# A change to a kernel

A Trainium2 kernel in raw Bass. Each change is traced through the code before it is run; then its result is given, and at the end why.

## The inputs

From the reference program:

~~~python
D_MODEL = 1024
BATCH = 1
SEQ = 512
DEPTH = 1
DEC_BATCH = 8
DEC_SEQ = 8
PAST_LEN = 512
PAGE_SIZE = 128
NSA_HEADS = 8
NSA_KV_HEADS = 2
NSA_GROUP = NSA_HEADS // NSA_KV_HEADS
HEAD_DIM = 64
CMP_LEN = 32
CMP_STRIDE = 16
CMP_HIDDEN = 4 * HEAD_DIM
SEL_BLOCK = 64
SEL_TOP = 16
WINDOW = 512
WIN_Q_BLOCK = 128
SEL_Q_BLOCK = 64
DN_HEADS = 8
DN_HEAD_DIM = 64
CONV_W = 4
DN_CHUNK = 64
NUM_BUCKETS = 32
MAX_DISTANCE = 128
N_GROUPS = 4
EXPERTS_PER_GROUP = 8
N_EXPERTS = N_GROUPS * EXPERTS_PER_GROUP
TOP_K_IN_GROUP = 2
D_EXPERT = D_MODEL // 4
EPS = 1e-6
NEG_INF = -1e30
F32 = jnp.float32
NSA_Q_DIM = NSA_HEADS * HEAD_DIM
NSA_KV_DIM = NSA_KV_HEADS * HEAD_DIM
DN_DIM = DN_HEADS * DN_HEAD_DIM
DN_CONV_DIM = 3 * DN_DIM
MIX_WIDTH = NSA_Q_DIM + DN_DIM
IN_SPLITS = (NSA_Q_DIM, NSA_KV_DIM, NSA_KV_DIM, NSA_KV_DIM, NSA_KV_DIM, NSA_KV_DIM, NSA_KV_DIM,
             3 * NSA_HEADS, DN_CONV_DIM, DN_HEADS, DN_HEADS, DN_DIM)
IN_DIM = sum(IN_SPLITS)
~~~

The reference program's inputs, by name, type and shape:

~~~text
x_prompt: float32 [1, 512, 1024]
x_sample: float32 [8, 8, 1024]
cache_cmp_k: float32 [1, 40, 128, 2, 64]
cache_cmp_v: float32 [1, 40, 128, 2, 64]
cache_sel_k: float32 [1, 40, 128, 2, 64]
cache_sel_v: float32 [1, 40, 128, 2, 64]
cache_win_k: float32 [1, 8, 512, 2, 64]
cache_win_v: float32 [1, 8, 512, 2, 64]
state_delta: float32 [1, 8, 8, 64, 64]
state_conv: float32 [1, 8, 3, 1536]
page_table: int32 [8, 4]
c_prompt: float32 [1, 1024]
c_sample: float32 [8, 1024]
rel_bias: float32 [32, 8]
w_ada: float32 [1, 1024, 6144]
b_ada: float32 [1, 6144]
norm_mix_g: float32 [1, 1024]
norm_ffn_g: float32 [1, 1024]
w_in: float32 [1, 1024, 3368]
cmp_pos_k: float32 [1, 32, 64]
cmp_w1_k: float32 [1, 2048, 256]
cmp_w2_k: float32 [1, 256, 64]
cmp_pos_v: float32 [1, 32, 64]
cmp_w1_v: float32 [1, 2048, 256]
cmp_w2_v: float32 [1, 256, 64]
conv_w: float32 [1, 4, 1536]
dn_a_log: float32 [1, 8]
dn_dt_bias: float32 [1, 8]
dn_norm_g: float32 [1, 64]
w_out: float32 [1, 1024, 1024]
router_group_w: float32 [1, 1024, 4]
router_group_b: float32 [1, 4]
router_expert_w: float32 [1, 1024, 32]
router_expert_b: float32 [1, 32]
expert_w_gate: float32 [1, 32, 1024, 256]
expert_w_up: float32 [1, 32, 1024, 256]
expert_w_down: float32 [1, 32, 256, 1024]
final_norm_g: float32 [1024]
~~~

## The kernel

This version passes the check below. Parts that the changes do not touch are left out, as marked.

~~~python
from contextlib import ExitStack
import math
import numpy as np
import concourse.bass as bass
from concourse import mybir
F32 = mybir.dt.float32
I32 = mybir.dt.int32
ALU = mybir.AluOpType
ACT = mybir.ActivationFunctionType
AX = mybir.AxisListType.X
P = 128
D = 1024
KD = D // P
SEQ = 512
NB = 8
TS = 8
NTOK = SEQ + NB * TS
TILES = 5
PT = SEQ // P
# ... lines 20 to 26 left out
G = H // KV
# ... lines 28 to 38 left out
NE = 32
NG = 4
EPG = NE // NG
DE = D // 4
# ... lines 43 to 56 left out
ROWS = [P] * PT + [NB * TS]
# ... lines 58 to 70 left out
        self.eng, self.sem, self.n = eng, sem, 0
# ... lines 72 to 77 left out
def stage_modulation(nc, m, sb, sem, t):
# ... lines 79 to 84 left out
    GROUPS = 6 * D // 512
    with ExitStack() as ctx:
        crow = ctx.enter_context(nc.sbuf_tensor("crow", [NSEQ, D], F32))
        cT = ctx.enter_context(nc.sbuf_tensor("cT", [P, KD, NSEQ], F32))
        bada = ctx.enter_context(nc.sbuf_tensor("bada", [NSEQ, 6 * D], F32))
        modrows = ctx.enter_context(nc.sbuf_tensor("modrows", [NSEQ, 6 * D], F32))
        wada = ctx.enter_context(nc.sbuf_tensor("wada", [P, 4, KD, 512], F32))
        gains = ctx.enter_context(nc.sbuf_tensor("gains", [NSEQ, 2, D], F32))
# ... lines 93 to 114 left out
        def _(pool):
            link = Chain(pool, pchain)
            link(nc.gpsimd.memset(m.ident[:], 0.0))
            nc.gpsimd.affine_select(out=m.ident[:], in_=m.ident[:], compare_op=ALU.not_equal, fill=1.0, base=0,
                                    pattern=[[-1, P]], channel_multiplier=1).then_inc(ident_ok, 1)
            link(nc.gpsimd.memset(m.ones[:], 1.0))
            link(nc.gpsimd.affine_select(out=m.before[:], in_=m.ones[:], compare_op=ALU.is_gt, fill=0.0, base=0,
                                         pattern=[[1, P]], channel_multiplier=-1))
            link(nc.gpsimd.affine_select(out=m.seen[:], in_=m.ones[:, 0:1], compare_op=ALU.is_ge, fill=0.0, base=1 - CMP_LEN,
                                         pattern=[[0, 1]], channel_multiplier=1))
# ... lines 125 to 154 left out
        def _(dve):
# ... lines 156 to 159 left out
            for v in range(2):
                bias(nc.vector.memset(rrow[:, v, :], NEG))
                for b in range(BUCKETS):
# ... lines 163 to 165 left out
                    nc.vector.tensor_copy(rrow[:, v, a:z], rbT[:, b:b + 1].to_broadcast([H, z - a])).then_inc(rb_ok, 1)
# ... lines 167 to 180 left out
def spread_rows(eng, m, dst, first, n, done):
    eng.dma_start(dst[:, 0].rearrange("p a d -> p (a d)"), m.mod_dram.ap()[0, first * D:(first + n) * D].partition_broadcast(P)).then_inc(done, 16)
    for b in range(NB):
        eng.dma_start(dst[b * TS:(b + 1) * TS, 1].rearrange("p a d -> p (a d)"),
                      m.mod_dram.ap()[1 + b, first * D:(first + n) * D].partition_broadcast(TS)).then_inc(done, 16)
SPREAD_DMAS = 1 + NB
def stage_projection(nc, m, sb, sem, t, outs):
# ... lines 188 to 205 left out
    before = lambda n, e: sum(o == e for o in own[:n + 1])
    with ExitStack() as ctx:
        wring = ctx.enter_context(nc.sbuf_tensor("wring", [P, 3, KD, ZB], F32))
        ssq = ctx.enter_context(nc.sbuf_tensor("ssq", [P, 3, TILES], F32))
        hT = ctx.enter_context(nc.sbuf_tensor("hT", [P, KD, NTOK], F32))
        hist = ctx.enter_context(nc.sbuf_tensor("hist", [NB * (CW - 1), CONVD], F32))
        x = ctx.enter_context(nc.sbuf_tensor("x", [P, TILES, D], F32))
        mod = ctx.enter_context(nc.sbuf_tensor("mod01", [P, 2, 2, D], F32))
        zero = m.mixT[0:T, :, :].rearrange("p c n -> p (c n)")[:, 0:D]
        convw = ctx.enter_context(nc.sbuf_tensor("convw", [CW, CONVD], F32))
        block = ctx.enter_context(nc.Block())
        def evacuate(eng, n, copy, done):
# ... lines 218 to 220 left out
            if chan:
                if g == QG:
                    copy(m.qT[:, i, :], PS[:, b:b + 2, :].rearrange("p b n -> p (b n)")[:, 0:NTOK]).then_inc(done, 1)
# ... lines 224 to 228 left out
            else:
                r = ROWS[i]
# ... lines 231 to 236 left out
        def copy_hT(dve, i):
            r, b = ROWS[i], 2 * (i % 2)
# ... lines 239 to 260 left out
        def _(pool):
            link = Chain(pool, masks)
            link(nc.gpsimd.memset(zero, 0.0))
            xs = m.xs_dram.ap().rearrange("(j p) d -> j p d", p=T)
            for j in range(NT):
                pool.dma_start(xs[j], zero).then_inc(zeroed, 16)
            for i, c in enumerate((HD, TS)):
# ... lines 268 to 270 left out
                link(nc.gpsimd.affine_select(out=u, in_=u, compare_op=ALU.is_ge, fill=0.0, base=0,
                                             pattern=[[-c, nb], [0, c]], channel_multiplier=1))
                link(nc.gpsimd.affine_select(out=u, in_=u, compare_op=ALU.is_ge, fill=0.0, base=c - 1,
                                             pattern=[[c, nb], [0, c]], channel_multiplier=-1))
                link(nc.gpsimd.affine_select(out=m.upinc[:, i, :], in_=m.same[:, i, :], compare_op=ALU.is_ge,
                                             fill=0.0, base=0, pattern=[[1, P]], channel_multiplier=-1))
                link(nc.gpsimd.tensor_scalar(m.upneg[:, i, :], m.upinc[:, i, :], 1.0, 1e30, ALU.subtract, ALU.mult))
            for c in range(2):
                link(nc.gpsimd.tensor_copy(m.chunk[:, c, :].rearrange("p (a j) -> p a j", j=HD),
                                           m.same[:, 0, c * HD:(c + 1) * HD].unsqueeze(1).to_broadcast([P, 2, HD])))
            link(nc.gpsimd.tensor_copy(m.bmask[:, :], m.same[:, 1, 0:NB * TS:TS]))
            for l in range(6):
# ... lines 283 to 286 left out
                link(nc.gpsimd.affine_select(out=u, in_=u, compare_op=ALU.is_ge, fill=0.0, base=-w,
                                             pattern=[[-2 * w, nb], [-P, 2], [0, w]], channel_multiplier=1))
                link(nc.gpsimd.affine_select(out=u, in_=u, compare_op=ALU.is_ge, fill=0.0, base=2 * w - 1,
                                             pattern=[[2 * w, nb], [0, 2], [0, w]], channel_multiplier=-1))
            pool.wait_ge(zeroed, 16 * NT)
        @block.scalar
        def _(act):
            for i in range(TILES):
                r = ROWS[i]
# ... lines 296 to 298 left out
                nc.scalar.activation(ssq[0:r, 1, i:i + 1], ssq[0:r, 0, i:i + 1], ACT.Sqrt, scale=1.0 / D, bias=m.eps[0:r, 0:1]).then_inc(rt, 1)
# ... lines 300 to 317 left out
        def _(dve):
# ... lines 319 to 322 left out
            for i in range(TILES):
                r, v = ROWS[i], VAR[i]
# ... lines 325 to 343 left out
        def _(pe):
            for i in range(TILES):
                r, b = ROWS[i], 2 * (i % 2)
# ... lines 347 to 360 left out
            for n, (g, i) in enumerate(units):
# ... lines 362 to 367 left out
                for k in range(KD):
                    s = dict(start=(k == 0), stop=(k == KD - 1))
                    if chan:
                        lhs = wring[:, g % 3, k, i * P:(i + 1) * P]
                        nc.tensor.matmul(PS[:, b, :], lhs, hT[:, k, 0:SEQ], **s)
                        last = nc.tensor.matmul(PS[:, b + 1, 0:NB * TS], lhs, hT[:, k, SEQ:NTOK], **s)
                    else:
                        r = ROWS[i]
# ... lines 376 to 385 left out
def stage_conv(nc, m, sb, sem, t, outs):
    PS = m.PS
    conv_ok, silu_ok, sq_ok, ss_ps, ss_ok, rt_ok = sem("conv_ok"), sem("csilu_ok"), sem("csq_ok"), sem("ss_ps"), sem("ss_ok"), sem("crt_ok")
    y_ok, kv_ps, kv_ok, chain, chainp = sem("y_ok"), sem("kv_ps"), sem("kv_ok"), sem("c_chain"), sem("c_chainp")
# ... lines 390 to 394 left out
    with ExitStack() as ctx:
        acc = ctx.enter_context(nc.sbuf_tensor("acc", [P, 2, XW], F32))
        sq = ctx.enter_context(nc.sbuf_tensor("sq", [P, 2, NPAD], F32))
# ... lines 398 to 411 left out
        def _(act):
            for c in range(NC_):
                act.wait_ge(conv_ok, c + 1)
                nc.scalar.activation(m.yT[:, c, 0:SEQ], acc[:, c % 2, 0:SEQ], ACT.Silu).then_inc(silu_ok, 1)
                nc.scalar.activation(m.yT[:, c, SEQ:NTOK].rearrange("p (b j) -> p b j", j=TS),
# ... lines 417 to 433 left out
        def _(dve):
            link = Chain(dve, chain)
            link(nc.vector.memset(m.yT[:, :, NTOK:NPAD], 0.0))
# ... lines 437 to 480 left out
def stage_delta(nc, m, sb, sem, t, outs):
    PS = m.PS
    st_in, gates_a, gch = sem("st_in"), sem("gates_a"), sem("d_gch")
    chain, achain = sem("d_chain"), sem("d_achain")
# ... lines 485 to 492 left out
    with ExitStack() as ctx:
        def tb(name, shape):
            return ctx.enter_context(nc.sbuf_tensor(name, shape, F32))
# ... lines 496 to 503 left out
        dm, egb, bt, qk, T, Y, Pm = [tb("w_" + x, wide) for x in ("dm", "egb", "bt", "qk", "T", "Y", "Pm")]
        gu, bi = Pm, T
# ... lines 506 to 559 left out
        def _(dve):
            link = Chain(dve, chain)
# ... lines 562 to 564 left out
            link(V.tensor_tensor(sp_[:, :, :], al, dtrow[:, :].unsqueeze(1).to_broadcast([P, TILES, DNH]), ALU.add))
# ... lines 566 to 572 left out
            link(V.tensor_tensor(g[:, :, :], g[:, :, :], arow[:, :].unsqueeze(1).to_broadcast([P, TILES, DNH]), ALU.mult))
# ... lines 574 to 580 left out
            V.tensor_tensor(gbm[:, :, :], m.bmask[:, :].unsqueeze(2).to_broadcast([P, NB, DNH]),
                            g[:, PT, :].unsqueeze(1).to_broadcast([P, NB, DNH]), ALU.mult).then_inc(mask_ok, 1)
            dve.wait_ge(mask_ok, 1)
            for i in range(TILES):
# ... lines 585 to 605 left out
                bc = lambda a: a.unsqueeze(2).to_broadcast([P, DNH, HD])
# ... lines 607 to 615 left out
                link(V.tensor_copy(T[:, :, :].rearrange("p e (m n) -> p (e m) n", n=P), m.ident[:, :].unsqueeze(1).to_broadcast([P, DNH, P])))
                V.tensor_copy(Y[:, :, :].rearrange("p e (m n) -> p (e m) n", n=P), m.ident[:, :].unsqueeze(1).to_broadcast([P, DNH, P])).then_inc(ty_ok, 1)
                dve.wait_ge(qk_ps, i + 1)
                V.tensor_tensor(qk[:, :, :], PS[:, 0:2, :], dm[:, :, :], ALU.mult).then_inc(qk_ok, 1)
                for h2 in range(2):
                    dve.wait_ge(eg_ok, 3 * i + 3)
                    rows = slice(h2 * HD, (h2 + 1) * HD)
                    link(V.tensor_tensor(qgT[rows, :, :], m.yT[rows, 0:M4, i * P:(i + 1) * P], egb[rows, h2, :].rearrange("p (m n) -> p m n", n=P), ALU.mult))
# ... lines 624 to 626 left out
                for l in range(LEVELS[i]):
                    n = sum(LEVELS[:i]) + l
                    for e in range(2):
                        dve.wait_ge(lp_ps, 2 * n + e + 1)
                        V.tensor_tensor(Pm[:, e, :].rearrange("p (m n) -> p m n", n=P), PS[:, 2 + e, :].rearrange("p (m n) -> p m n", n=P),
                                        m.level[:, l, :].unsqueeze(1).to_broadcast([P, M4, P]), ALU.mult).then_inc(lp_ok, 1)
                    for e in range(2):
                        dve.wait_ge(lt_ps, 2 * n + e + 1)
                        V.tensor_tensor(T[:, e, :], T[:, e, :], PS[:, 4 + e, :], ALU.subtract)
# ... lines 636 to 646 left out
                if v == 0:
                    for c in range(2):
# ... lines 649 to 656 left out
                        for e in range(2):
                            rows = slice(e * HD, (e + 1) * HD)
                            dve.wait_ge(so_ps, n + 1)
                            link(V.tensor_tensor(S[rows], S[rows], egl[rows, c, e::2].unsqueeze(2).to_broadcast([HD, M4, HD]), ALU.mult))
# ... lines 661 to 667 left out
                else:
# ... lines 669 to 674 left out
                    V.tensor_tensor(vm[:, :, :], vf[:, :].unsqueeze(1).to_broadcast([P, NB, 512]),
                                    m.bmask[:, :].unsqueeze(2).to_broadcast([P, NB, 512]), ALU.mult).then_inc(vm_ok, 1)
                    dve.wait_ge(so_ps, 2 * PT + 1)
                    for e in range(2):
                        rows = slice(e * HD, (e + 1) * HD)
                        link(V.tensor_tensor(Ss[rows], Ss[rows], egls[rows, :, e::2].unsqueeze(3).to_broadcast([HD, NB, M4, HD]), ALU.mult))
# ... lines 681 to 699 left out
                link(V.tensor_tensor(o3, o3, grow[:, :].unsqueeze(1).to_broadcast([P, DNH, HD]), ALU.mult))
                V.tensor_tensor(o[:, :], o[:, :], dgs[:, :], ALU.mult).then_inc(o_fin, 1)
                dve.wait_ge(o_ps, i + 1)
                w = ROWS[i]
                V.tensor_copy(m.mixT[:, M4:2 * M4, i * P:i * P + w], PS[:, 0, :].rearrange("p (c n) -> p c n", n=P)[:, :, 0:w]).then_inc(o_T, 1)
        @block.tensor
        def _(pe):
# ... lines 707 to 709 left out
            for i in range(TILES):
# ... lines 711 to 747 left out
                for l in range(LEVELS[i]):
                    n = sum(LEVELS[:i]) + l
                    for e in range(2):
                        if l:
                            pe.wait_ge(lt_ok, 2 * n - 1 + e)
                        for mm in range(M4):
                            last = MM(PS[:, 2 + e, col(mm)], bt[:, e, col(mm)], T[:, e, col(mm)], start=True, stop=True)
# ... lines 755 to 822 left out
LP = CMP_LEN // 2
NPAIR = LS // 2
NCOL = NSEQ * NCMP
def load_pages(nc, eng, pt_sb, done, moves):
    with nc.Fori(0, NB, engines=[eng.engine]) as b:
        for pg in range(PAGES):
            page = eng.value_load(pt_sb[0:1, bass.ds(b * PAGES + pg, 1)], min_val=0, max_val=NPOOL - 1)
            for dst, src in moves(b, pg, page):
                eng.dma_start(dst, src).then_inc(done, 16)
def stage_compress(nc, m, sb, sem, t, outs):
    PS = m.PS
    pt_in, raw_in, new_in, w_in = sem("c_pt_in"), sem("c_raw_in"), sem("c_new_in"), sem("c_w_in")
    pos_ps, pos_ok, tr_ps, tr_a, tr_v = sem("pos_ps"), sem("pos_ok"), sem("tr_ps"), sem("tr_a"), sem("tr_v")
    hid_ps, hb_ok, hid_ok, out_ps, out_ok = sem("hid_ps"), sem("hb_ok"), sem("hid_ok"), sem("out_ps"), sem("out_ok")
    with ExitStack() as ctx:
        def tb(name, shape, dt=F32):
            return ctx.enter_context(nc.sbuf_tensor(name, shape, dt))
        pt = tb("pt", [1, NB * PAGES], I32)
# ... lines 841 to 848 left out
        pos = tb("cmp_pos", [LP, 2, P])
# ... lines 850 to 856 left out
        def _(sp):
            sp.dma_start(pt[:, :], t["page_table"].rearrange("b p -> (b p)").unsqueeze(0)).then_inc(pt_in, 16)
            for s in range(2):
                sp.dma_start(W1[s][:, :, :], t["cmp_w1_k" if s == 0 else "cmp_w1_v"][0].rearrange("(l p) n -> p l n", p=P)).then_inc(w_in, 16)
                sp.dma_start(pos[:, s, :], t["cmp_pos_k" if s == 0 else "cmp_pos_v"][0].rearrange("(l e) d -> l (e d)", e=2)).then_inc(w_in, 16)
# ... lines 862 to 866 left out
            def moves(b, pg, page):
                for s in range(2):
                    for v in range(KV):
                        src = pools[s][0, bass.ds(page, 1), :, v, :].rearrange("o (q e) d -> q (o e) d", e=2)
                        dst = raw[(pg % 2) * HD:(pg % 2 + 1) * HD, s, bass.ds(b * 2 + pg // 2, 1), v * P:(v + 1) * P]
# ... lines 872 to 895 left out
        def _(pe):
            MM = nc.tensor.matmul
            pe.wait_ge(w_in, 16 * 7)
            for s in range(2):
                last = nc.tensor.transpose(PS[:, 7, s * LP:(s + 1) * LP], pos[:, s, :], m.ident[0:LP, 0:LP])
            last.then_inc(pos_ps, 1)
            pe.wait_ge(pos_ok, 1)
# ... lines 903 to 963 left out
        def _(dve):
            dve.wait_ge(pos_ps, 1)
            nc.vector.tensor_copy(posT[:, :, :], PS[:, 7, 0:2 * LP].rearrange("p (s l) -> p s l", s=2)).then_inc(pos_ok, 1)
# ... lines 967 to 978 left out
def stage_keys(nc, m, sb, sem, t, outs):
# ... lines 980 to 982 left out
    with ExitStack() as ctx:
        pt = ctx.enter_context(nc.sbuf_tensor("pt2", [1, NB * PAGES], I32))
# ... lines 985 to 989 left out
        def _(sp):
            sp.dma_start(pt[:, :], t["page_table"].rearrange("b p -> (b p)").unsqueeze(0)).then_inc(pt_in, 16)
# ... lines 992 to 995 left out
            def moves(b, pg, page):
                for s in range(2):
                    dst = (kraw[:, 0] if s == 0 else m.V[:, 0])[:, bass.ds(b * PAGES + pg, 1), :].rearrange("p o n -> p (o n)")
                    yield dst, pools[s][0, bass.ds(page, 1)].rearrange("o p k d -> (o p) (k d)")
# ... lines 1000 to 1002 left out
            sp.dma_start(m.strip[:, :, :], bass.AP(m.rb_rep, RB_C - (SEQ - P), [[H * RB_W - 1, P], [RB_W, H], [1, STRIP]])).then_inc(bias_in, 16)
            for r in range(2):
                for v in range(2):
                    for h in range(H):
                        sp.dma_start(m.biasS[64 * r + TS * h:64 * r + TS * h + TS, v, :],
                                     bass.AP(m.rb_rep, v * P * H * RB_W + h * RB_W + RB_C - PAST, [[H * RB_W - 1, TS], [1, LS]])).then_inc(bias_in, 16)
# ... lines 1009 to 1046 left out
def stage_attention(nc, m, sb, sem, t, outs):
# ... lines 1048 to 1050 left out
    o_ps, o_ok, chain, pn_ok, ot_ps, ot_ok, gchain = [sem("a_" + x) for x in ("o_ps", "o_ok", "chain", "pn_ok", "ot_ps", "ot_ok", "gchain")]
# ... lines 1052 to 1065 left out
    with ExitStack() as ctx:
        def tb(name, shape):
            return ctx.enter_context(nc.sbuf_tensor(name, shape, F32))
# ... lines 1069 to 1123 left out
        def _(dve):
            V = nc.vector
            link = Chain(dve, chain)
            link(V.memset(Qs[:, :, :], 0.0))
            for v in range(KV):
                rows = slice(v * HD, (v + 1) * HD)
                for r in range(2):
                    base = r * 64 + v * G * TS
                    src = m.qT[rows, :, SEQ:].rearrange("p g (q r t) -> p r q g t", r=2, t=TS)[:, r]
                    for q in range(NB // 2):
                        last = V.tensor_copy(Qs[rows, 2 * q + r, base:base + G * TS].rearrange("p (g t) -> p g t", g=G), src[:, q])
# ... lines 1135 to 1179 left out
            def outputs(u):
                kind, br, a, i = units[u]
                if kind == "p":
# ... lines 1183 to 1191 left out
                    bc = gr[:, :].unsqueeze(2).to_broadcast([P, G, HD])
# ... lines 1193 to 1233 left out
        def _(pe):
# ... lines 1235 to 1257 left out
            def turn(u):
# ... lines 1259 to 1299 left out
                kind, br, a, i = units[u]
                if kind == "p" and br == WIN and a == KV - 1:
                    pe.wait_ge(o_ok, i + 1)
                    for c in range(4):
                        last = nc.tensor.transpose(PS[:, 7 - u % 2, c * P:(c + 1) * P], o[:, i % 2, c * P:(c + 1) * P], m.ident[:, :])
                    last.then_inc(ot_ps, 1)
                    pe.wait_ge(ot_ok, i + 1)
                if kind == "s" and br == WIN:
                    pe.wait_ge(o_ok, PT + a + 1)
                    for r in range(2):
                        last = nc.tensor.transpose(PS[:, 7 - a % 2, r * 64:(r + 1) * 64], oS[:, r, :, :].rearrange("p u d -> p (u d)"), m.ident[0:64, 0:64])
                    last.then_inc(ot_ps, 1)
                    pe.wait_ge(ot_ok, PT + a + 1)
            for u in range(len(units) + 1):
                if u < len(units):
                    scores(u)
                if u:
                    turn(u - 1)
                    values(u - 1)
                    finish(u - 1)
T = 64
# ... lines 1321 to 1338 stand in the diff
        ssq = tb("ssq_r", [P, 3, TILES])
        lg = tb("lg", [P, TILES, NG + NE])
# ... lines 1341 to 1348 stand in the diff
        oh8 = tb("oh8", [P, 2, TILES, EPG])
        p12 = tb("p12", [P, 2, TILES])
        E = tb("E", [P, 2, TILES, NE])
        C = tb("C", [P, TILES, NE])
        tmp = tb("tmp_r", [P, TILES, NE])
        big = tb("big", [P, NE, KMAX])
# ... lines 1355 to 1362 stand in the diff
            for half in range(2):
                sp.dma_start(wo[:, :, half * 512:(half + 1) * 512], t["w_out"][0].rearrange("(c p) n -> p c n", p=P)[:, :, half * 512:(half + 1) * 512]).then_inc(w_in, 16)
            for i in range(PT):
                sp.dma_start(m.x2[:, i, :], t["x_prompt"][0, i * P:(i + 1) * P, :]).then_inc(x_in, 16)
            sp.dma_start(m.x2[0:NB * TS, PT, :], t["x_sample"].rearrange("b j d -> (b j) d")).then_inc(x_in, 16)
            spread_rows(sp, m, mod, 2, 3, mod_in)
            sp.dma_start(rw[:, :, 0:NG], t["router_group_w"][0].rearrange("(k p) n -> p k n", p=P)).then_inc(r_in, 16)
            sp.dma_start(rw[:, :, NG:], t["router_expert_w"][0].rearrange("(k p) n -> p k n", p=P)).then_inc(r_in, 16)
            sp.dma_start(rb[:, 0:NG], t["router_group_b"][0].partition_broadcast(P)).then_inc(r_in, 16)
            sp.dma_start(rb[:, NG:], t["router_expert_b"][0].partition_broadcast(P)).then_inc(r_in, 16)
        @block.gpsimd
        def _(pool):
            link = Chain(pool, pch)
            link(nc.gpsimd.iota(it[:, :], pattern=[[-1, NE]], base=NE, channel_multiplier=0))
# ... lines 1377 to 1391 stand in the diff
            pe.wait_ge(w_in, 32)
            for i in range(TILES + 1):
                if i < TILES:
                    r, b = ROWS[i], 2 * (i % 2)
                    if i >= 2:
                        pe.wait_ge(x2_ok, i - 1)
                    for half in range(2):
                        for c in range(8):
                            last = MM(PS[0:r, b + half, :], m.mixT[:, c, i * P:i * P + r], wo[:, c, half * 512:(half + 1) * 512], start=(c == 0), stop=(c == 7))
                    last.then_inc(y_ps, 1)
                if i:
                    j = i - 1
                    r = ROWS[j]
                    pe.wait_ge(h_ok, j + 1)
                    if j:
                        pe.wait_ge(hT_ok, j)
                    for k in range(KD):
                        last = nc.tensor.transpose(PS[:, 4 + k // 4, (k % 4) * P:(k % 4) * P + r], h2[0:r, j, k * P:(k + 1) * P], m.ident[0:r, 0:r])
                    last.then_inc(hT_ps, 1)
                    pe.wait_ge(hT_ok, j + 1)
                    if j == 0:
                        pe.wait_ge(r_in, 64)
                    for k in range(KD):
                        last = MM(PS[0:r, 6, j * 40:j * 40 + NG + NE], hT[:, j % 2, k, 0:r], rw[:, k, :], start=(k == 0), stop=(k == KD - 1))
                    last.then_inc(lg_ps, 1)
            pe.wait_ge(cnt_ok, 1)
            for i in range(TILES):
                for j in range(i + 1):
                    MM(PS[:, 7, i * NE:(i + 1) * NE], m.before[:, :] if j == i else m.ones[:, :], C[:, j, :], start=(j == 0), stop=(j == i))
            for j in range(TILES):
                last = MM(PS[:, 7, TILES * NE:(TILES + 1) * NE], m.ones[:, :], C[:, j, :], start=(j == 0), stop=(j == TILES - 1))
            last.then_inc(cnt_ps, 1)
        @block.scalar
        def _(act):
            for i in range(TILES):
                r = ROWS[i]
                act.wait_ge(x2_ok, i + 1)
                nc.scalar.activation(h2[0:r, i, :], m.x2[0:r, i, :], ACT.Square, accum_out=ssq[0:r, 0, i:i + 1]).then_inc(sq_ok, 1)
                act.wait_ge(sq_ok, i + 1)
                nc.scalar.activation(ssq[0:r, 1, i:i + 1], ssq[0:r, 0, i:i + 1], ACT.Sqrt, scale=1.0 / D, bias=m.eps[0:r, 0:1]).then_inc(rt_ok, 1)
            act.wait_ge(exp_in, 1)
            nc.scalar.activation(e4[:, :, :], e4[:, :, :], ACT.Exp).then_inc(exp_ok, 1)
            act.wait_ge(exp_in, 2)
            nc.scalar.activation(pe8[:, :, :], pe8[:, :, :], ACT.Exp).then_inc(exp_ok, 1)
        @block.vector
        def _(dve):
            V = nc.vector
            link = Chain(dve, chain)
            dve.wait_ge(x_in, 16 * TILES)
            dve.wait_ge(mod_in, 16 * SPREAD_DMAS)
            link(V.memset(lg[:, :, :], 0.0))
            for i in range(TILES):
                r, b, v = ROWS[i], 2 * (i % 2), VAR[i]
                dve.wait_ge(y_ps, i + 1)
                link(V.tensor_tensor(h2[0:r, i, :], PS[0:r, b:b + 2, :].rearrange("p b n -> p (b n)"), mod[0:r, v, 0, :], ALU.mult))
                V.tensor_tensor(m.x2[0:r, i, :], m.x2[0:r, i, :], h2[0:r, i, :], ALU.add).then_inc(x2_ok, 1)
                dve.wait_ge(rt_ok, i + 1)
                link(V.reciprocal(ssq[0:r, 2, i:i + 1], ssq[0:r, 1, i:i + 1]))
                link(V.scalar_tensor_tensor(out=h2[0:r, i, :], in0=m.x2[0:r, i, :], scalar=ssq[0:r, 2, i:i + 1], in1=mod[0:r, v, 2, :], op0=ALU.mult, op1=ALU.mult))
                V.tensor_tensor(h2[0:r, i, :], h2[0:r, i, :], mod[0:r, v, 1, :], ALU.add).then_inc(h_ok, 1)
                dve.wait_ge(hT_ps, i + 1)
                V.tensor_copy(hT[:, i % 2, :, 0:r], PS[:, 4:6, :].rearrange("p b (k n) -> p (b k) n", n=P)[:, :, 0:r]).then_inc(hT_ok, 1)
            dve.wait_ge(lg_ps, TILES)
# ... lines 1455 to 1461 stand in the diff
            def first_of(dst, val, top, tmp_, n):
                link(V.tensor_tensor(tmp_, val, bc(top, n), ALU.is_equal))
                link(V.tensor_tensor(tmp_, tmp_, dn(n), ALU.mult))
                link(V.tensor_reduce(s1[:, :], tmp_, AX, ALU.max))
                link(V.tensor_tensor(dst, tmp_, bc(s1[:, :], n), ALU.is_equal))
            link(V.tensor_reduce(wgt[:, :], g4, AX, ALU.max))
            first_of(oh4[:, :, :], g4, wgt[:, :], a4[:, :, :], NG)
            V.tensor_tensor(e4[:, :, :], g4, bc(wgt[:, :], NG), ALU.subtract).then_inc(exp_in, 1)
            l32 = lg[:, :, NG:].rearrange("p i (g e) -> p i g e", g=NG)
            link(V.tensor_tensor(tmp[:, :, :].rearrange("p i (g e) -> p i g e", g=NG), l32, oh4[:, :, :].unsqueeze(3).to_broadcast([P, TILES, NG, EPG]), ALU.mult))
            link(V.tensor_reduce(le[:, :, :], tmp[:, :, :].rearrange("p i (g e) -> p i e g", g=NG), AX, ALU.add))
            link(V.tensor_reduce(s1[:, :], le[:, :, :], AX, ALU.max))
            V.tensor_tensor(pe8[:, :, :], le[:, :, :], bc(s1[:, :], EPG), ALU.subtract).then_inc(exp_in, 1)
            dve.wait_ge(exp_ok, 1)
            link(V.tensor_reduce(wgt[:, :], e4[:, :, :], AX, ALU.add))
            link(V.reciprocal(wgt[:, :], wgt[:, :]))
            dve.wait_ge(exp_ok, 2)
            link(V.tensor_reduce(s1[:, :], pe8[:, :, :], AX, ALU.add))
            link(V.reciprocal(s1[:, :], s1[:, :]))
            link(V.tensor_tensor(pe8[:, :, :], pe8[:, :, :], bc(s1[:, :], EPG), ALU.mult))
            for c in range(TOPK):
# ... lines 1483 to 1487 left out
            link(V.reciprocal(s1[:, :], s1[:, :]))
            link(V.tensor_tensor(s1[:, :], s1[:, :], wgt[:, :], ALU.mult))
            for c in range(TOPK):
                link(V.tensor_tensor(m.choice[:, c, :], p12[:, c, :], s1[:, :], ALU.mult))
                link(V.tensor_tensor(E[:, c].rearrange("p i (g e) -> p i g e", g=NG), oh4[:, :, :].unsqueeze(3).to_broadcast([P, TILES, NG, EPG]),
                                     oh8[:, c].unsqueeze(2).to_broadcast([P, TILES, NG, EPG]), ALU.mult))
            link(V.memset(E[NB * TS:P, :, PT, :], 0.0))
            V.tensor_tensor(C[:, :, :], E[:, 0], E[:, 1], ALU.add).then_inc(cnt_ok, 1)
            dve.wait_ge(cnt_ps, 1)
            link(V.tensor_tensor(big[:, :, :], PS[:, 7, TILES * NE:(TILES + 1) * NE].unsqueeze(2).to_broadcast([P, NE, KMAX]),
                                 kt[:, :].unsqueeze(1).to_broadcast([P, NE, KMAX]), ALU.is_gt))
            link(V.tensor_reduce(base[:, :], big[:, :, :], AX, ALU.add))
            link(V.tensor_copy(ends[:, 0, :], base[:, :]))
            a = 0
            for s in (1, 2, 4, 8, 16):
                link(V.tensor_copy(ends[:, 1 - a, 0:s], ends[:, a, 0:s]))
                link(V.tensor_tensor(ends[:, 1 - a, s:NE], ends[:, a, s:NE], ends[:, a, 0:NE - s], ALU.add))
                a = 1 - a
            link(V.tensor_tensor(base[:, :], ends[:, a, :], base[:, :], ALU.subtract))
            link(V.tensor_scalar(base[:, :], base[:, :], float(T), None, ALU.mult))
            for c in range(TOPK):
# ... lines 1509 to 1516 stand in the diff
            link(V.tensor_scalar(tef[:, :], tef[:, :], float(NE - 1), None, ALU.min))
            link(V.tensor_copy(m.te[:, 0, :], tef[:, :]))
# ... lines 1519 to 1524 stand in the diff
    with ExitStack() as ctx:
        def tb(name, shape):
            return ctx.enter_context(nc.sbuf_tensor(name, shape, F32))
        wg, wu, wd = tb("wg", [P, RING, KD, DE]), tb("wu", [P, RING, KD, DE]), tb("wd", [P, RING, DC, D])
        xr, xT = tb("xr", [T, 2, D]), tb("xsT", [P, 2, KD, T])
        sg, he = tb("sg", [P, 2, DC * T]), tb("he", [P, 2, DC * T])
        yr = tb("yr", [T, 2, D])
        block = ctx.enter_context(nc.Block())
        @block.sync
        def _(sp):
            def step(s):
                if not s.exists(0):
                    return
                s.wait(sp, dn_ps, s.tile(-RING + 1))
                e = sp.value_load(s.at(m.te[0:1, 0, :], 1), min_val=0, max_val=NE - 1)
                skip = {}
                if s.may_be_unused():
                    used = sp.value_load(s.at(m.te[0:1, 1, :], 1), min_val=0, max_val=1)
                    skip = dict(cond=used > 0, cond_hint=True)
                k = s.slot(0, RING)
                sp.dma_start(wg[:, k], t["expert_w_gate"][0, bass.ds(e, 1)].rearrange("o (k p) n -> p (o k) n", p=P), **skip).then_inc(w_in[k], 16)
                sp.dma_start(wu[:, k], t["expert_w_up"][0, bass.ds(e, 1)].rearrange("o (k p) n -> p (o k) n", p=P), **skip).then_inc(w_in[k], 16)
                sp.dma_start(wd[:, k], t["expert_w_down"][0, bass.ds(e, 1)].rearrange("o (c p) n -> p (o c) n", p=P), **skip).then_inc(w_in[k], 16)
# ... lines 1548 to 1553 stand in the diff
                s.wait(pool, t_ps, s.tile(-1))
                k = s.slot(0, 2)
                pool.dma_start(xr[:, k, :], s.rows(m.xs_dram, 0)).then_inc(x_in[k], 16)
            run_steps(nc, pool, step)
        @block.tensor
        def _(pe):
            MM = nc.tensor.matmul
            def rows_in(s, d):
                s.wait(pe, x_in[s.slot(d, 2)], s.fills(d, 2) * 16)
            def turn(s, d):
                k = s.slot(d, 2)
                for c in range(KD):
                    last = nc.tensor.transpose(PS[:, c // 4, (c % 4) * P:(c % 4) * P + T], xr[:, k, c * P:(c + 1) * P], m.ident[0:T, 0:T])
                last.then_inc(t_ps, 1)
            def gate_up(s):
                k, k2 = s.slot(0, RING), s.slot(0, 2)
                s.wait(pe, t_ok, s.tile(1))
                s.wait(pe, w_in[k], s.fills(0, RING) * 48)
                s.wait(pe, he_ok, s.tile(-1))
                for j, w in enumerate((wg, wu)):
                    for c in range(DC):
                        for q in range(KD):
                            last = MM(PS[:, 2 + k2, (j * DC + c) * T:(j * DC + c + 1) * T], w[:, k, q, c * P:(c + 1) * P], xT[:, k2, q, :], start=(q == 0), stop=(q == KD - 1))
                last.then_inc(gu_ps, 1)
            def down(s):
                k, k2 = s.slot(-1, RING), s.slot(-1, 2)
# ... lines 1580 to 1582 left out
                for half in range(2):
                    for c in range(DC):
                        last = MM(PS[0:T, 4 + 2 * k2 + half, :], he[:, k2, c * T:(c + 1) * T], wd[:, k, c, half * 512:(half + 1) * 512], start=(c == 0), stop=(c == DC - 1))
                last.then_inc(dn_ps, 1)
            def step(s):
                if s.first():
                    rows_in(s, 0)
                    turn(s, 0)
# ... lines 1591 to 1594 left out
                if s.exists(1):
                    turn(s, 1)
# ... lines 1597 to 1600 left out
        def _(act):
            def step(s):
                if s.exists(0):
# ... lines 1604 to 1606 left out
                    nc.scalar.activation(sg[:, k, :], PS[:, 2 + k, 0:DC * T], ACT.Silu).then_inc(silu_ok, 1)
                if s.exists(-1):
# ... lines 1609 to 1611 left out
                    nc.scalar.copy(yr[:, k, 0:512], PS[0:T, 4 + 2 * k, :]).then_inc(y_a, 1)
# ... lines 1613 to 1616 left out
            for k in range(2):
                act.wait_ge(y_out[k], 16 * ((NT - k + 1) // 2))
        @block.vector
        def _(dve):
            V = nc.vector
            def take_x(s, d):
# ... lines 1623 to 1625 left out
                V.tensor_copy(xT[:, k], PS[:, 0:2, :].rearrange("p b (c n) -> p (b c) n", n=P)[:, :, 0:T]).then_inc(t_ok, 1)
            def step(s):
                if s.first():
                    take_x(s, 0)
                if s.exists(0):
                    k = s.slot(0, 2)
                    s.wait(dve, silu_ok, s.tile(1))
                    s.wait(dve, dn_ps, s.tile(-1))
                    V.tensor_tensor(he[:, k, :], sg[:, k, :], PS[:, 2 + k, DC * T:2 * DC * T], ALU.mult).then_inc(he_ok, 1)
                if s.exists(1):
                    take_x(s, 1)
                if s.exists(-1):
                    k = s.slot(-1, 2)
                    s.wait(dve, dn_ps, s.tile(0))
                    s.wait(dve, y_out[k], (s.fills(-1, 2) - 1) * 16)
                    V.tensor_copy(yr[:, k, 512:], PS[0:T, 5 + 2 * k, :]).then_inc(y_v, 1)
            run_steps(nc, dve, step)
class Step:
    def __init__(self, turn, k):
        self.turn, self.k = turn, k
    def tile(self, d):
        return self.turn * RING + (self.k + d)
    def slot(self, d, ring):
        return (self.k + d) % ring
    def fills(self, d, ring):
        return self.turn * (RING // ring) + ((self.k + d) // ring + 1)
    def first(self):
        return isinstance(self.turn, int) and self.tile(0) == 0
# ... lines 1654 to 1668 stand in the diff
    for k in range(RING):
        step(Step(0, k))
    with nc.Fori(1, (NT - 1) // RING, engines=[eng.engine]) as turn:
        for k in range(RING):
            step(Step(turn, k))
    for s in range((NT - 1) // RING * RING, NT + 1):
        step(Step(s // RING, s % RING))
def stage_final(nc, m, sb, sem, t, outs):
    mod_in, g_in, a_in, o_ok, out_done, sq, rt, chain = [sem("f_" + x) for x in ("mod_in", "g_in", "a_in", "o_ok", "out_done", "sq", "rt", "chain")]
    row_in = [[sem(f"f_row{c}{k}") for k in range(2)] for c in range(TOPK)]
    with ExitStack() as ctx:
        def tb(name, shape):
            return ctx.enter_context(nc.sbuf_tensor(name, shape, F32))
        mod = tb("mod_f", [P, 2, 1, D])
        fg = tb("fg", [P, D])
        rows = tb("rows", [P, TOPK, 2, D])
        junk = tb("junk_f", [P, D])
        ssq = tb("ssq_f", [P, 3, TILES])
        block = ctx.enter_context(nc.Block())
        @block.sync
        def _(sp):
# ... lines 1690 to 1699 left out
        def _(pool):
            for i in range(TILES):
                r = ROWS[i]
                for c in range(TOPK):
                    if i >= 2:
                        pool.wait_ge(a_in, i - 1)
                    pool.indirect_dma_start(rows[0:r, c, i % 2, :], None, m.ys_dram.ap(),
                                            bass.IndirectOffsetOnAxis(ap=m.pos[0:r, c * TILES + i:c * TILES + i + 1], axis=0)).then_inc(row_in[c][i % 2], 16)
        @block.scalar
        def _(act):
            for i in range(TILES):
                r = ROWS[i]
# ... lines 1712 to 1714 left out
                nc.scalar.activation(ssq[0:r, 1, i:i + 1], ssq[0:r, 0, i:i + 1], ACT.Sqrt, scale=1.0 / D, bias=m.eps[0:r, 0:1]).then_inc(rt, 1)
        @block.vector
        def _(dve):
            V = nc.vector
            link = Chain(dve, chain)
            dve.wait_ge(mod_in, 16 * SPREAD_DMAS)
            dve.wait_ge(g_in, 16)
            def normalise(i):
                r = ROWS[i]
# ... lines 1724 to 1726 left out
            for i in range(TILES):
                r, v = ROWS[i], VAR[i]
                for c in range(TOPK):
# ... lines 1730 to 1738 left out
def build(nc, ins, outs):
    t = ins
    with ExitStack() as ctx:
        def sb(name, shape, dt=F32):
            return ctx.enter_context(nc.sbuf_tensor(name, shape, dt))
        held = []
        def sem(name):
            held.append(nc.alloc_semaphore(name))
            return held[-1]
        def stage(function):
            function(nc, m, sb, sem, t, outs)
            nc.clear_and_free_semaphores(held[:])
            held.clear()
            nc.all_engine_barrier()
        m = Bufs()
        m.PS = ctx.enter_context(nc.psum_tensor("PS", [P, 8, 512], F32))
        m.ident = sb("ident", [P, P])
        m.ones = sb("ones", [P, P])
        m.before = sb("before", [P, P])
        m.eps = sb("eps", [P, 3])
        m.seen = sb("seen", [P, 1])
        m.gate_dram = nc.dram_tensor("gate_dram", [NB * TS, 24], F32)
        m.xs_dram = nc.dram_tensor("xs_dram", [NT * T, D], F32)
# ... lines 1762 to 1768 stand in the diff
        m.mod_dram = nc.dram_tensor("mod_dram", [NSEQ, 6 * D], F32)
        stage(lambda *a: stage_modulation(*a[:5]))
        with ExitStack() as att:
            m.z = att.enter_context(nc.sbuf_tensor("z", [P, TILES, ZW], F32))
            m.qT = att.enter_context(nc.sbuf_tensor("qT", [P, G, NTOK], F32))
            with ExitStack() as dn:
                m.same = dn.enter_context(nc.sbuf_tensor("same", [P, 2, P], F32))
                m.upinc = dn.enter_context(nc.sbuf_tensor("upinc", [P, 2, P], F32))
                m.upneg = dn.enter_context(nc.sbuf_tensor("upneg", [P, 2, P], F32))
                m.chunk = dn.enter_context(nc.sbuf_tensor("chunk", [P, 2, P], F32))
                m.bmask = dn.enter_context(nc.sbuf_tensor("bmask", [P, NB], F32))
                m.level = dn.enter_context(nc.sbuf_tensor("level", [P, 6, P], F32))
                m.convwT = dn.enter_context(nc.sbuf_tensor("convwT", [P, 12, CW], F32))
                m.xc = dn.enter_context(nc.sbuf_tensor("xc", [P, 12, CW - 1 + SEQ + NB * (TS + CW - 1)], F32))
                stage(stage_projection)
                with nc.sbuf_tensor("yT", [P, 12, NPAD], F32) as m.yT, nc.sbuf_tensor("kvt", [P, TILES, 2 * DNH * HD], F32) as m.kvt:
                    stage(stage_conv)
                    stage(stage_delta)
            m.kcT = att.enter_context(nc.sbuf_tensor("kcT", [P, NSEQ * NCMP], F32))
            m.vc = att.enter_context(nc.sbuf_tensor("vc", [NCMP, NSEQ, P], F32))
            stage(stage_compress)
            m.KT = att.enter_context(nc.sbuf_tensor("KT", [P, 2, NSEQ, LS], F32))
            m.V = att.enter_context(nc.sbuf_tensor("V", [P, 2, NB * PAGES, P], F32))
            m.Vn = att.enter_context(nc.sbuf_tensor("Vn", [TS, 2, NB, P], F32))
            m.strip = att.enter_context(nc.sbuf_tensor("strip", [P, H, STRIP], F32))
            m.biasS = att.enter_context(nc.sbuf_tensor("biasS", [P, 2, LS], F32))
# ... lines 1795 to 1800 stand in the diff
_INS = ['x_prompt', 'x_sample', 'cache_cmp_k', 'cache_cmp_v', 'cache_sel_k', 'cache_sel_v', 'cache_win_k', 'cache_win_v',
        'state_delta', 'state_conv', 'page_table', 'c_prompt', 'c_sample', 'rel_bias', 'w_ada', 'b_ada', 'norm_mix_g',
        'norm_ffn_g', 'w_in', 'cmp_pos_k', 'cmp_w1_k', 'cmp_w2_k', 'cmp_pos_v', 'cmp_w1_v', 'cmp_w2_v', 'conv_w', 'dn_a_log',
        'dn_dt_bias', 'dn_norm_g', 'w_out', 'router_group_w', 'router_group_b', 'router_expert_w', 'router_expert_b',
        'expert_w_gate', 'expert_w_up', 'expert_w_down', 'final_norm_g']
_OUTS = ([(1, SEQ, D), (NB, TS, D)] + [(1, 1, SEQ, KV, HD)] * 6 + [(1, 1, DNH, HD, HD), (1, 1, CW - 1, CONVD)]
         + [(1, NB, TS, KV, HD)] * 4 + [(1, NB, PAST, KV, HD)] * 2 + [(1, NB, DNH, HD, HD), (1, NB, CW - 1, CONVD)])
def kernel(**inputs):
    import numpy as _np
    import concourse.bacc as _bacc
    from concourse import mybir as _mybir
    from concourse.bass_utils import run_bass_kernel_spmd as _run
    nc = _bacc.Bacc("TRN2", target_bir_lowering=False, num_devices=1)
    arrays, ins = {}, {}
    for name in _INS:
        a = _np.ascontiguousarray(inputs[name])
        arrays[f"in_{name}_dram"] = a
        ins[name] = nc.dram_tensor(f"in_{name}_dram", a.shape, _mybir.dt.from_np(a.dtype), kind="ExternalInput").ap()
    outs = [nc.dram_tensor(f"out_{i}_dram", s, _mybir.dt.float32, kind="ExternalOutput").ap() for i, s in enumerate(_OUTS)]
    build(nc, ins, outs)
    r = _run(nc, [arrays], core_ids=[0])
    return tuple(r.results[0][f"out_{i}_dram"] for i in range(len(_OUTS)))
~~~

## The check

Each version is built for the chip and then run in the instruction-level simulator with its race detector on. The run must end, and the outputs must be finite and agree with the reference within bounds. A version can fail by a data race, a semaphore race, a deadlock, NaN or inf, wrong values, a read of memory that it has not written, or a refusal by the build. The simulator fills memory that was never written with NaN and refuses most reads of bytes that still belong to an earlier tile. The race detector takes semaphore waits and drains, with what follows from them, as order. Queue order serves between TensorE's matmuls and transposes, except in the row-tile case below; on another engine it does not order a compute instruction's write after an earlier compute instruction's read, whatever the distance. It also counts as data races, when nothing orders them, two engines on one PSUM bank and 32-partition quadrant, reads included; two matmuls from different row tiles of one tiling mode into one bank and quadrant; and two Pool instructions in which different Q7 cores both read or both write the same 16 partitions, the cores being counted from each operand's start partition. A wait on an engine's compute instruction covers its earlier compute instructions. Most reads of SBUF or PSUM bytes last written under another tensor's name are refused, padding included.

## Change 1, to the kernel above

~~~diff
--- before.py
+++ after.py
@@ -1321,18 +1321,20 @@
 TOPK = 2
 NT = (TOPK * NTOK + NE * (T - 1)) // T
 RING = 4
+TURNS = -(-NT // RING)
+FRONT = NT - NT // RING
 def stage_route(nc, m, sb, sem, t, outs):
     PS = m.PS
     w_in, x_in, mod_in, r_in = sem("r_w_in"), sem("r_x_in"), sem("r_mod_in"), sem("r_r_in")
     y_ps, x2_ok, sq_ok, rt_ok, h_ok, hT_ps, hT_ok, lg_ps = [sem("r_" + x) for x in ("y_ps", "x2_ok", "sq_ok", "rt_ok", "h_ok", "hT_ps", "hT_ok", "lg_ps")]
-    chain, pch, exp_in, exp_ok, cnt_ok, cnt_ps, pos_ok, xs_out = [sem("r_" + x) for x in ("chain", "pch", "exp_in", "exp_ok", "cnt_ok", "cnt_ps", "pos_ok", "xs_out")]
+    chain, pch, exp_in, exp_ok, cnt_ok, cnt_ps = [sem("r_" + x) for x in ("chain", "pch", "exp_in", "exp_ok", "cnt_ok", "cnt_ps")]
     KMAX = -(-NTOK // T)
     with ExitStack() as ctx:
         def tb(name, shape, dt=F32):
             return ctx.enter_context(nc.sbuf_tensor(name, shape, dt))
         wo = tb("wo", [P, 8, D])
         mod = tb("mod_r", [P, 2, 3, D])
-        h2 = tb("h2", [P, TILES, D])
+        h2 = m.h2
         hT = tb("h2T", [P, 2, KD, P])
         rw = tb("rw", [P, KD, NG + NE])
         rb = tb("rb", [P, NG + NE])
@@ -1341,8 +1343,8 @@
         it = tb("it", [P, NE], I32)
         down = tb("down", [P, NE])
         kt = tb("kt", [P, KMAX])
-        iti = tb("iti", [1, NT], I32)
-        itf = tb("itf", [1, NT])
+        iti = tb("iti", [1, TURNS, RING], I32)
+        itf = tb("itf", [1, TURNS * RING])
         a4, oh4, e4 = tb("a4", [P, TILES, NG]), tb("oh4", [P, TILES, NG]), tb("e4", [P, TILES, NG])
         s1, wgt = tb("s1", [P, TILES]), tb("wgt", [P, TILES])
         le, pe8, a8 = tb("le", [P, TILES, EPG]), tb("pe8", [P, TILES, EPG]), tb("a8", [P, TILES, EPG])
@@ -1355,8 +1357,8 @@
         ends = tb("ends", [P, 2, NE])
         base = tb("base", [P, NE])
         posf = tb("posf", [P, 2, TILES])
-        tef = tb("tef", [1, NT])
-        bige = tb("bige", [1, NT, NE])
+        tef = tb("tef", [1, TURNS * RING])
+        bige = tb("bige", [1, TURNS * RING, NE])
         block = ctx.enter_context(nc.Block())
         @block.sync
         def _(sp):
@@ -1377,15 +1379,9 @@
             link(nc.gpsimd.tensor_copy(down[:, :], it[:, :]))
             link(nc.gpsimd.iota(it[:, 0:KMAX], pattern=[[T, KMAX]], base=0, channel_multiplier=0))
             link(nc.gpsimd.tensor_copy(kt[:, :], it[:, 0:KMAX]))
-            link(nc.gpsimd.iota(iti[:, :], pattern=[[1, NT]], base=0, channel_multiplier=0))
-            link(nc.gpsimd.tensor_copy(itf[:, :], iti[:, :]))
-            pool.wait_ge(pos_ok, 1)
-            for i in range(TILES):
-                r = ROWS[i]
-                for c in range(TOPK):
-                    pool.indirect_dma_start(m.xs_dram.ap(), bass.IndirectOffsetOnAxis(ap=m.pos[0:r, c * TILES + i:c * TILES + i + 1], axis=0),
-                                            h2[0:r, i, :], None).then_inc(xs_out, 16)
-            pool.wait_ge(xs_out, 16 * TILES * TOPK)
+            link(nc.gpsimd.iota(iti[:, :, 0:RING - 1], pattern=[[RING - 1, TURNS], [1, RING - 1]], base=0, channel_multiplier=0))
+            link(nc.gpsimd.iota(iti[:, :, RING - 1], pattern=[[1, TURNS]], base=FRONT, channel_multiplier=0))
+            link(nc.gpsimd.tensor_copy(itf[:, :], iti[:, :, :].rearrange("p t k -> p (t k)")))
         @block.tensor
         def _(pe):
             MM = nc.tensor.matmul
@@ -1455,7 +1451,7 @@
             for i in range(TILES):
                 r = ROWS[i]
                 link(V.tensor_tensor(lg[0:r, i, :], PS[0:r, 6, i * 40:i * 40 + NG + NE], rb[0:r, :], ALU.add))
-            dve.wait_ge(pch, 6)
+            dve.wait_ge(pch, 7)
             g4 = lg[:, :, 0:NG]
             bc = lambda a, n: a.unsqueeze(2).to_broadcast([P, TILES, n])
             dn = lambda n: down[:, NE - n:].unsqueeze(1).to_broadcast([P, TILES, n])
@@ -1509,8 +1505,8 @@
                 link(V.tensor_tensor(tmp[:, :, :], PS[:, 7, 0:TILES * NE].rearrange("p (i e) -> p i e", e=NE), base[:, :].unsqueeze(1).to_broadcast([P, TILES, NE]), ALU.add))
                 link(V.tensor_tensor(tmp[:, :, :], tmp[:, :, :], E[:, c], ALU.mult))
                 link(V.tensor_reduce(posf[:, c, :], tmp[:, :, :], AX, ALU.add))
-            V.tensor_copy(m.pos[:, :], posf[:, :, :].rearrange("p c i -> p (c i)")).then_inc(pos_ok, 1)
-            link(V.tensor_tensor(bige[:, :, :], ends[0:1, a, :].unsqueeze(1).to_broadcast([1, NT, NE]), itf[:, :].unsqueeze(2).to_broadcast([1, NT, NE]), ALU.is_le))
+            link(V.tensor_copy(m.pos[:, :], posf[:, :, :].rearrange("p c i -> p (c i)")))
+            link(V.tensor_tensor(bige[:, :, :], ends[0:1, a, :].unsqueeze(1).to_broadcast([1, TURNS * RING, NE]), itf[:, :].unsqueeze(2).to_broadcast([1, TURNS * RING, NE]), ALU.is_le))
             link(V.tensor_reduce(tef[:, :], bige[:, :, :], AX, ALU.add))
             link(V.tensor_scalar(itf[:, :], tef[:, :], float(NE), None, ALU.is_lt))
             link(V.tensor_copy(m.te[:, 1, :], itf[:, :]))
@@ -1519,6 +1515,7 @@
 def stage_experts(nc, m, sb, sem, t, outs):
     PS = m.PS
     w_in = [sem(f"e_w_in{i}") for i in range(RING)]
+    xs_out = sem("e_xs_out")
     x_in, y_out = [sem(f"e_x_in{i}") for i in range(2)], [sem(f"e_y_out{i}") for i in range(2)]
     t_ps, t_ok, gu_ps, silu_ok, he_ok, dn_ps, y_a, y_v = [sem("e_" + x) for x in ("t_ps", "t_ok", "gu_ps", "silu_ok", "he_ok", "dn_ps", "y_a", "y_v")]
     DC = DE // P
@@ -1548,6 +1545,12 @@
             run_steps(nc, sp, step)
         @block.gpsimd
         def _(pool):
+            for i in range(TILES):
+                r = ROWS[i]
+                for c in range(TOPK):
+                    pool.indirect_dma_start(m.xs_dram.ap(), bass.IndirectOffsetOnAxis(ap=m.pos[0:r, c * TILES + i:c * TILES + i + 1], axis=0),
+                                            m.h2[0:r, i, :], None).then_inc(xs_out, 16)
+            pool.wait_ge(xs_out, 16 * TILES * TOPK)
             def step(s):
                 if not s.exists(0):
                     return
@@ -1654,15 +1657,18 @@
     def exists(self, d):
         return not isinstance(self.turn, int) or 0 <= self.tile(d) < NT
     def may_be_unused(self):
-        return not isinstance(self.turn, int) or self.tile(0) >= TOPK * NTOK // T
+        return not isinstance(self.turn, int) or self.sorted_tile(0) >= TOPK * NTOK // T
     def wait(self, eng, sem, value):
         if not isinstance(value, int) or value > 0:
             eng.wait_ge(sem, value)
     def at(self, ap, n):
         s = self.tile(0)
         return ap[:, s:s + n] if isinstance(s, int) else ap[:, bass.ds(s, n)]
+    def sorted_tile(self, d):
+        turn, k = self.turn + (self.k + d) // RING, (self.k + d) % RING
+        return turn + FRONT if k == RING - 1 else turn * (RING - 1) + k
     def rows(self, dram, d):
-        s = self.tile(d)
+        s = self.sorted_tile(d)
         ap = dram.ap().rearrange("(j p) d -> j p d", p=T)
         return ap[s] if isinstance(s, int) else ap[bass.ds(s, 1)].rearrange("o p d -> (o p) d")
 def run_steps(nc, eng, step):
@@ -1762,7 +1768,7 @@
         m.ys_dram = nc.dram_tensor("ys_dram", [NT * T, D], F32)
         m.pos = sb("pos", [P, TOPK * TILES], I32)
         m.choice = sb("choice", [P, TOPK, TILES])
-        m.te = sb("te", [1, 2, NT], I32)
+        m.te = sb("te", [1, 2, TURNS * RING], I32)
         m.mixT = sb("mixT", [P, 8, NTOK])
         m.rb_dram = nc.dram_tensor("rb_dram", [2, H, RB_W], F32)
         m.rb_rep = nc.dram_tensor("rb_rep", [P + TS, H * RB_W], F32)
@@ -1795,6 +1801,7 @@
             stage(stage_keys)
             stage(stage_attention)
         m.x2 = sb("x2", [P, TILES, D])
+        m.h2 = sb("h2", [P, TILES, D])
         stage(stage_route)
         stage(stage_experts)
         stage(stage_final)
~~~

### Trace

1. Diff, in order.
- Constants: adds TURNS and FRONT.
- Route semaphores: `pos_ok` and `xs_out` leave the route stage. `h2` becomes `m.h2`.
- `iti`, `itf`, `tef`, `bige` grow from NT to TURNS*RING entries.
- Pool in route: one iota becomes two, and the scatter is removed.
- DVE in route: `wait_ge(pch, 6)` becomes 7. The `m.pos` copy is now linked.
- Experts: new semaphore `e_xs_out`, and the scatter is placed at the head of the Pool stream.
- Step: `sorted_tile` is added and used by `may_be_unused` and `rows`.
- build: `m.te` is widened, and `m.h2` is allocated after `m.x2`.

2. Constants. NTOK = 512 + 64 = 576. NT = (1152 + 32*63)//64 = 3168//64 = 49. TURNS = 13, FRONT = 49 - 12 = 37, TURNS*RING = 52.

3. Is the new order a permutation? Step 4t+k with k<3 takes sorted tile 3t+k. Steps 0,1,2 give 0,1,2; steps 4,5,6 give 3,4,5; turn 11 gives 33,34,35; step 48 gives 36. With k=3, turns 0..11 give 37..48. Together these are 0..48, each once. For d=-1 at k=0, `(self.k + d) // RING` is -1 and the remainder 3, so the tile is turn-1+37, the previous step's. `nc.Fori(1, (NT - 1) // RING` runs turns 1..11, so dynamic indices reach at most 48. The bijection holds.

4. Does `te` agree with it? `iti[:, :, 0:RING - 1]` has pattern [[3,13],[1,3]], giving 3t+k; `iti[:, :, RING - 1]` has [[1,13]] from base 37. Flattened entry 4t+k therefore equals the sorted tile, and `at` reads entry `self.tile(0)`. Entries 49..51 hold 37, 38, 49 and no existing step loads them. All 52 entries of `iti` are written before the float copy. The broadcasts [1,52,32] match `bige`.

5. The Pool count. The links printed are the iota and copy for `down`, the iota and copy for `kt`, then two iotas and one copy: 7. DVE waits for 7, so it sees the last copy into `itf`. `pos_ok` has lost both its increment and its only wait, so nothing hangs there.

6. The moved scatter. `m.pos` is written by a linked DVE copy, then `all_engine_barrier` ends route; `m.h2` was last written under that same name in route and is outside route's ExitStack. Rows 0:r of `m.h2` are the written ones, with r = 64 for the fifth tile. The ten DMAs each add 16 and Pool waits for 160, the full total, before the first `xr` load. The Trainium skill says the full completion count means the data landed, so the loads see the scattered rows. The padding rows of `xs_dram` come from the zeroing in projection, waited there with `zeroed`. Nothing is open.

7. Space. `h2` adds 20 KiB to experts: wg, wu, wd are 32 KiB each, xr 8, xT 4, sg and he 1 each, yr 8, about 118 KiB; x2, h2 and mixT add 58. That is 176 KiB plus small tensors, well below 208. In route `h2` only changes owner, and the growth is under 1 KiB.

8. Which steps may skip their weights? `may_be_unused` tests sorted_tile(0) >= 1152//64 = 18. At turn 0, steps 0,1,2 have sorted tiles 0,1,2 and load without a condition. Step 3 has sorted tile 37, so `skip = dict(cond=used > 0, cond_hint=True)` applies. Before the change, steps 0..3 were tiles 0..3, always used, so all four weight slots were written unconditionally in turn 0.

9. Who fills slot 3 now? `s.slot(0, RING)` is (k) % 4, so slot 3 belongs only to k=3 steps, with sorted tiles 37..48. These are the tail. A tile is used when some expert's end exceeds it; `used` is `tef < NE` at that entry. The used count is the sum of ceil(n_e/64) over 32 experts with 1152 choices, mean 36 per expert. If no expert exceeds 64 the count is at most 32. To reach tile 37 the sum must be at least 38, meaning at least six extra tiles above one per expert. A balanced estimate is 18 + 16 = 34. So tile 37 is most likely unused, and the following ones with it.

10. Does PE skip as well? In `gate_up` the only guards are `t_ok`, `w_in[k]` reaching fills*48, and `he_ok`; the matmul `MM(PS[:, 2 + k2, ...], w[:, k, q, c * P:(c + 1) * P], xT[:, k2, q, :]` is unconditional. Step 3 waits for w_in[3] >= 48; the skipped copies must still give their increments, as tail tiles needed in the ring before. PE then reads wg[:,3], wu[:,3] and later wd[:,3].

11. What do those bytes hold? wg is the first tensor of experts, 32 KiB, after x2 and h2. Route's first tensor, `wo`, is also 32 KiB at the same stack place. So if slots are given in stack order, wg[:,3], at 24 to 32 KiB, lies on bytes last written as `wo`. The check refuses most reads of bytes last written under another name. If they were fresh instead, they would be NaN. Either way the first `gate_up` of slot 3 reads weights never loaded under that name.

12. Could it matter only for discarded values? Results of unused tiles are not gathered by `m.pos`, so wrong numbers there would be harmless. The read itself is what is refused, before any result counts. On chance: if routing is uneven enough that at least 38 tiles are used, step 3 loads and slot 3 is filled from then on; that alone would save it.

13. Remaining places. `rows` for the y output is in left-out lines, but `sorted_tile` serves both drams alike, and `m.pos` still holds sorted positions, so the gather agrees. Pool's `x_in` counts use step numbers and are unchanged.

14. Weighing: permutation, table, counts, scatter and space all close. The one fault is that ring slot 3 loses its unconditional first fill, and PE reads it at step 3. It depends on the routing data, not on schedule, and ordinary routing triggers it. The forecast is a refused read of expert weight bytes not written under that tensor.

Verdict before the run: it reads memory that it has not written, or goes out of bounds (chance of passing: 8 in 100).

### Result

The version read memory that it had not written, or went out of bounds.

~~~text
RuntimeError: Attempt to read data for sbuf tensor wg (id: 145) accessed memory that's potentially conflicting with
  - wo (line 1334, 
~~~

## Trying a fix

Steps 8 to 11 found it. The `wg` read (id 145) is slot 3's first matmul; the bytes belong to `wo`, whose number 1334 is route's `tb` return. The message is cut there. `may_be_unused` must stay false throughout turn 0, covering `wg`, `wu` and `wd` together.

~~~diff
--- before.py
+++ after.py
@@ -1658,5 +1658,5 @@
         return not isinstance(self.turn, int) or 0 <= self.tile(d) < NT
     def may_be_unused(self):
-        return not isinstance(self.turn, int) or self.sorted_tile(0) >= TOPK * NTOK // T
+        return not isinstance(self.turn, int) or (self.turn > 0 and self.sorted_tile(0) >= TOPK * NTOK // T)
     def wait(self, eng, sem, value):
         if not isinstance(value, int) or value > 0:
~~~

Steps 0 to 3 now fill all four slots unconditionally; every later skip leaves its slot holding loaded weights. Entry 3 of `m.te` is clamped to at most 31, so the extra load is in bounds, and the increments stay 48 per fill. The interleaved order and moved scatter remain. No space is added. The remaining risk is a second fault in the dynamic row indices or in left-out lines that the early stop hid. Chance of passing: 90 in 100.

The patched version passed the check.

The run confirms that loading slot 3 at step 3 ends the refused read, and no second fault showed in the simulator; the patched version was not run on a chip. The patch cures the fault, since the slot now holds loaded weights before PE reads it. It gives up one thing: step 3 can no longer skip its three weight copies when tile 37 is unused. The new order and the moved scatter stay.

## Why change 1 failed

The deciding rule is the check's: most reads of bytes last written under another tensor's name are refused. Before the change, `self.tile(0)` at step 3 was 3, below 18, so turn 0 filled all four slots without a condition. The message gives no slot, but the patch alters only step 3's copies, and it passed; so the failing read was of slot 3.

By the code, only the checker objects: an unused tile has its own rows in `ys_dram`, and `m.pos` points at none of them. The lines that store those rows are left out, and no chip run is shown.

The trace in hindsight. The forecast of the trace was right, and steps 8 to 11 decided it. Recounted: NT 49, FRONT 37, threshold 18, seven links on `pch`, each `wg` slot 8 KiB, so slot 3 lies at 24 to 32 KiB.

Four points rested on a guess or unseen lines. Step 9 guessed that tile 37 is unused; the result fits that. Step 10 assumed that skipped copies still increment `w_in`; the run came as far as reading `wg`, which fits. Step 11 assumed stack placement of `wg` on `wo`; the message confirms the overlap. Step 13's output rows stand in left-out lines, and the patched version, which keeps the new order, supports its reading.

To carry over. When a change reorders which tiles a ring's steps process, recompute for the first trip of each slot whether its load can now be skipped while the consumer still reads the slot.
